# A change to a kernel

A Trainium2 kernel in Tile for eight cores. Each change is traced through the code before it is run; then its result is given, and at the end why.

## The inputs

From the reference program:

~~~python
D_MODEL = 1024
BATCH = 1
SEQ = 1024
DEPTH = 2
CTX_LEN = 256
GRID_W = 64
ROPE_THETA = 10000.0
NORM_EPS = 1e-6
RET_HEADS = 4
RET_DK = 32
RET_DV = 64
RET_CHUNK = 128
RET_WIDTH = RET_HEADS * RET_DV
MLA_HEADS = 8
MLA_Q_RANK = 384
MLA_KV_RANK = 256
MLA_NOPE = 64
MLA_ROPE = 32
MLA_DV = 64
MLA_SCALE = (MLA_NOPE + MLA_ROPE) ** -0.5
ATTN_BLOCK = 128
MLA_WIDTH = MLA_HEADS * MLA_DV
POOL_WINDOWS = (2, 4, 8, 16)
POOL_GROUP = 64
POOL_WIDTH = 4 * POOL_GROUP
MIX_WIDTH = RET_WIDTH + MLA_WIDTH + POOL_WIDTH
IN_SECTIONS = (RET_HEADS * RET_DK, RET_HEADS * RET_DK, RET_WIDTH, RET_WIDTH,
               MLA_Q_RANK, MLA_KV_RANK, MLA_ROPE, POOL_WIDTH)
IN_WIDTH = 2 * RET_HEADS * RET_DK + 2 * RET_WIDTH + MLA_Q_RANK + MLA_KV_RANK + MLA_ROPE + POOL_WIDTH
D_FF = 2816
CONV_WIDTH = 3
kernel_name = 'hybrid_ret_mla_pool_prefix_dit'
~~~

The reference program's inputs, by name, type and shape, before any split over the cores:

~~~text
x: bfloat16 [1, 1024, 1024]
c: bfloat16 [1, 1024]
ctx: bfloat16 [1, 256, 1024]
c_ctx: bfloat16 [1024]
w_mod: bfloat16 [2, 1024, 6144]
b_mod: bfloat16 [2, 6144]
norm1_g: bfloat16 [2, 1024]
w_in: bfloat16 [2, 1024, 1696]
ret_decay_f: bfloat16 [2, 4]
ret_decay_b: bfloat16 [2, 4]
mla_q_norm_g: bfloat16 [2, 384]
w_uq: bfloat16 [2, 384, 768]
mla_kv_norm_g: bfloat16 [2, 256]
w_ukv: bfloat16 [2, 256, 1024]
pool_w: bfloat16 [2, 4, 64, 64]
pool_scale: bfloat16 [2, 256]
w_out: bfloat16 [2, 1024, 1024]
norm2_g: bfloat16 [2, 1024]
w_up: bfloat16 [2, 1024, 5632]
conv_w: bfloat16 [2, 3, 5632]
conv_b: bfloat16 [2, 5632]
w_down: bfloat16 [2, 2816, 1024]
final_norm_g: bfloat16 [1024]
~~~

## The kernel

This version passes the check below. Parts that the changes do not touch are left out, as marked.

~~~python
import numpy as np
import ml_dtypes
import concourse.bass as bass
from concourse import mybir
from concourse.bass import ds
from concourse.libnrt import PhysicalAddress, get_dma_mask_from_physical, logical_to_physical_core_id
BF = mybir.dt.bfloat16
F32 = mybir.dt.float32
ALU = mybir.AluOpType
ACT = mybir.ActivationFunctionType
AX = mybir.AxisListType
GROUPS = [list(range(8))]
R8 = ("core_a", "core_b", "hbm")
P = 128
# ... lines 15 to 18 left out
NT = 160
# ... lines 20 to 43 left out
def _tables():
# ... lines 45 to 47 left out
    qc = np.zeros((P, 8, NT), np.float32)
# ... lines 49 to 55 left out
    for r in range(8):
        sl, sc = slice(128 * r, 128 * r + 128), slice(32 * r, 32 * r + 32)
# ... lines 58 to 60 left out
        hc = np.zeros((8, 16, 4, 32), np.float32)
        if r > 0:
            h[r - 1, 8:] = bl[:, 128 * r - 8:128 * r, sl].transpose(1, 0, 2)
            hc[r - 1, 8:] = bc[:, 32 * r - 8:32 * r, sc].transpose(1, 0, 2)
        if r < 7:
            h[r + 1, :8] = bl[:, 128 * r + 128:128 * r + 136, sl].transpose(1, 0, 2)
            hc[r + 1, :8] = bc[:, 32 * r + 32:32 * r + 40, sc].transpose(1, 0, 2)
        pb[r, :, 512:1024] = h.reshape(P, 512)
        pb[r, :, 1152:1280] = hc.reshape(P, 128)
# ... lines 70 to 107 left out
    cf[:, 547] = np.minimum(t, 31)
    for h in range(4):
        cf[32 * h:32 * h + 32, 548 + h] = 1
    cf[:, 552:556] = cf[:, 548:552] * KS
    return _bf(cb), cf, _bf(pb), pf
def kernel(tc, ins, outs):
    nc = tc.nc
    out = outs[0]
    V, A, G, T, S = nc.vector, nc.scalar, nc.gpsimd, nc.tensor, nc.sync
    cbn, cfn, pbn, pfn = _tables()
    cb_d, cf_d = nc.inline_tensor(cbn, name="cb_tab"), nc.inline_tensor(cfn, name="cf_tab")
    pb_d, pf_d = nc.inline_tensor(pbn, name="pb_tab"), nc.inline_tensor(pfn, name="pf_tab")
    pid = nc.partition_id()
    sb = tc.sbuf_pool(name="sb", bufs=1)
    wp = tc.sbuf_pool(name="wp", bufs=NB)
    ps = tc.tile_pool(name="ps", bufs=8, space=bass.MemoryType.PSUM)
    with sb as sb, wp as wp, ps as ps:
        def after(inst, first, sync=False):
            first = getattr(first, "ins", first)
            kind = mybir.DependencyClass.Sync if sync else mybir.DependencyClass.NoSync
# ... lines 128 to 135 stand in the diff
        st0 = tl([32, 128], BF, "st0")
        S.dma_start(out=st0[0:8, :], in_=ins["c"][0].rearrange("(a f) -> a f", f=128))
        S.dma_start(out=st0[8:16, :], in_=ins["c_ctx"].rearrange("(a f) -> a f", f=128))
        cb = tl([P, 1584], BF, "cb")
        G.dma_start(out=cb[:, 0:128], in_=cb_d[:, 0:128])
        cf = tl([P, 556], F32, "cf")
        G.dma_start(out=cf[:], in_=cf_d[:])
        lgr = tl([P, 2, 2, 4], BF, "lgr")
        for f, nm in enumerate(("ret_decay_f", "ret_decay_b")):
            A.dma_start(out=lgr[:, :, f, :], in_=ins[nm][:, :].partition_broadcast(P))
        wm0 = tl([P, 8, 256], BF, "wm0")
        S.dma_start(out=wm0[:], in_=ins["w_mod"][0].rearrange("(k p) n -> p k n", p=P)[:, :, ds(pid * 256, 256)])
        xin = tl([P, 1024], BF, "xin")
        xcin = tl([32, 1024], BF, "xcin")
        A.dma_start(out=xin[:], in_=ins["x"][0])
        A.dma_start(out=xcin[:], in_=ins["ctx"][0])
        off = {}
        stg = [tl([P, 128], BF, f"stg{i}") for i in range(4)]
        cur = [0]
        def stage(key, ap, per, eng):
            n = ap.shape[0]
# ... lines 157 to 159 left out
            while done < n:
                i, r = divmod(cur[0], P)
                m = min(n - done, P - r)
                d_ = eng.dma_start(out=stg[i][r:r + m, :], in_=ap[done:done + m, :])
                if eng is S:
# ... lines 165 to 186 left out
        def wdma(dst, src):
            i = S.dma_start(out=dst, in_=src)
# ... lines 189 to 193 left out
        def wdma2(dst, src):
            wdma(dst[:, 0:4], src[:, 0:4])
            wdma(dst[:, 4:8], src[:, 4:8])
        def wtile():
            return wp.tile([P, 8, 512], BF, name="w", tag="w", bufs=NB)
# ... lines 199 to 244 left out
        def load_ffn(l):
            w = ins["w_up"][l].rearrange("(k p) (ab n) -> p k ab n", p=P, ab=2)
            ups = []
            for c in range(11):
                t = wp.tile([P, 8, 2, 256], BF, name="w", tag="w", bufs=NB)
# ... lines 250 to 254 left out
            for c in range(6):
                t = wp.tile([P, 4, 1024], BF, name="w", tag="w", bufs=NB)
# ... lines 257 to 262 left out
        ident = cb[:, 0:128]
# ... lines 264 to 274 left out
        pt = pa([P, 16], BF)
        T.transpose(pt[:], st0[0:16, :], ident[0:16, 0:16])
        cr = tl([P, 16], F32, "cr")
        V.tensor_copy(cr[:], pt[:])
# ... lines 279 to 285 left out
        modT = [tl([P, 48, 2], F32, f"modT{l}") for l in range(2)]
        def mod_mm(dst, wt, m0, n):
            pm = pa([P, n, 2])
# ... lines 289 to 292 left out
            V.tensor_copy(dst, pm[:])
# ... lines 294 to 296 left out
        def gather(dst, src, pat, stream=None):
            with tc.collective(replica_groups=GROUPS, shared_outs=[dst], sems=1) as c:
                inc = c.remote_dma_broadcast_einops(dst, src, remote_sem=c.sems[0], repeat=pat)
                gate.append(c.last_trigger)
                c.wait_inc(c.sems[0], inc, acquire=[dst])
        def a2a(dst, src, pat, **kw):
            with tc.collective(replica_groups=GROUPS, shared_outs=[dst], sems=1) as c:
                inc = c.remote_dma_broadcast_einops(dst, src, remote_sem=c.sems[0], rearrange=pat, **kw)
                c.wait_inc(c.sems[0], inc, acquire=[dst])
        gather(mr0[:], ms0[:], "R p m a -> S p R m a")
        xT = tl([P, 8, NT], F32, "xT")
        for k in range(8):
            pt = pa([P, NT], BF)
            T.transpose(pt[:, 0:128], xin[:, 128 * k:128 * k + 128], ident)
            T.transpose(pt[:, 128:160], xcin[:, 128 * k:128 * k + 128], ident[0:32, 0:32])
            (V.tensor_copy if k % 2 else A.copy)(xT[:, k, :], pt[:])
# ... lines 313 to 315 left out
        vT = tl([P, 4, 128], F32, "vT")
        def vec_tile(i):
            n = (126, 128, 128, 120)[i]
            pt = pa([P, 128], BF)
            T.transpose(pt[:, 0:n], stg[i][0:n, :], ident[0:n, 0:n])
            V.tensor_copy(vT[:, i, 0:n], pt[:, 0:n])
        vf = vT[:].rearrange("p a b -> p (a b)")
        def vec(key, n):
            return vf[:, off[key]:off[key] + n]
        vec_tile(0)
        V.tensor_tensor(modT[0][:, 0:16, :], mr0[:].rearrange("p r m a -> p (r m) a"),
# ... lines 327 to 346 left out
        def decay_kd(l, step=2):
            if step != 1:
                kd = tl([P, 4, 4], F32, f"kd{l}")
                for i in range(4):
                    (G if l else V).tensor_scalar(kd[:, i, :], lgh[:, l, i % 2, :], cf[:, 544 + i:545 + i], None, ALU.mult)
                decs[l] = [kd]
            if step:
                A.activation(decs[l][0][:], decs[l][0][:], ACT.Exp)
# ... lines 355 to 364 left out
        def dec_tab(l):
            D, TF, TB, TC, co, rows = decs[l][1:7]
            for dst, r, n in zip((TF, TB, TC), rows, (128, 128, 32)):
                (G if l else V).tensor_tensor(dst[:], r[:, 0:n].unsqueeze(1).to_broadcast([P, 4, n]),
# ... lines 369 to 373 left out
        def dec_e(l, h):
            if h == 0:
                es[l] = sb.tile([P, 2, 4, 128], F32, name="dtmp", tag="W", bufs=1)
            if l:
                if h < 2:
                    G.tensor_tensor(es[l][:, h], cf[:, 128 * h:128 * h + 128].unsqueeze(1).to_broadcast([P, 4, 128]),
                                    lgh[:, l, h, :].unsqueeze(2).to_broadcast([P, 4, 128]), ALU.mult)
                elif h == 2:
                    G.tensor_tensor(es[l][:, 0], es[l][:, 0], es[l][:, 1], ALU.add)
                return
            es0 = es[l][:, 0]
            V.tensor_scalar(es0[:, h, :], cf[:, 0:128], lgh[:, l, 0, h:h + 1], None, ALU.mult)
            V.scalar_tensor_tensor(es0[:, h, :], cf[:, 128:256], lgh[:, l, 1, h:h + 1], es0[:, h, :], ALU.mult, ALU.add)
# ... lines 387 to 390 left out
        hT = tl([P, 8, NT], BF, "hT")
        h2e = tl([P, 8, 164], BF, "h2e")
        K_aug = sb.tile([97, 1280], BF, name="K_aug", tag="xin", bufs=1)
        Q_aug = sb.tile([97, 1280], BF, name="Q_aug", tag="xcin", bufs=1)
# ... lines 395 to 399 left out
        ckv_all = tl([P, 2, 8, NT], BF, "ckv_all")
        kr_all = tl([32, 8, NT], BF, "kr_all")
        ea = tl([P, 2, 256], BF, "ea")
        def rstd_from(dst, psum):
            A.activation(dst, psum, ACT.Ln, bias=epsc[0:dst.shape[0], :])
            A.activation(dst, dst, ACT.Exp, scale=-0.5)
        def warm(n, rhs=None):
            if rhs is None:
                rhs = last_sq[0][:, 0:4, 0:128]
            pw = pa([P, 4, 128])
            for _ in range(n):
                T.matmul(pw[:], lhsT=ident, rhs=rhs, start=True, stop=True)
        last_sq = [None]
        lctp = [None]
        def modnorm(n, a, sh, outap, he=None, keep=0):
            sq = tl([P, 8, NT], BF, "sq")
            last_sq[0] = sq
            for q_ in range(4):
                s_ = slice(2 * q_, 2 * q_ + 2)
                if q_ == 3 or (q_ == 1 and n > 128):
                    V.tensor_tensor(sq[:, s_, 0:n], xT[:, s_, 0:n], xT[:, s_, 0:n], ALU.mult)
                else:
                    i = A.activation(sq[:, s_, 0:n], xT[:, s_, 0:n], ACT.Square)
                    if lctp[0] is not None:
                        after(i, lctp[0])
            lctp[0] = None
            pn = pa([P, NT])
            for k in range(8):
                T.matmul(pn[:, 0:n], lhsT=ones[:, 0, :], rhs=sq[:, k, 0:n], start=(k == 0), stop=(k == 7))
            if keep:
                warm(keep)
            rs = tl([P, NT], F32, "rs")
            rstd_from(rs[:, 0:n], pn[:, 0:n])
            hl = None
            if he is not None:
                for c, cols in enumerate((slice(0, 128, 127), slice(128, 160, 31))):
# ... lines 436 to 443 left out
            def rest(trigger=None):
                xn = sb.tile([P, 8, NT], F32, name="xn", tag="yT", bufs=1)
                for q_ in range(4):
                    s_ = slice(2 * q_, 2 * q_ + 2)
                    i = (G if q_ == 3 and (he is None or n == 128) else V).tensor_tensor(xn[:, s_, 0:n], xT[:, s_, 0:n], rs[:, 0:n].unsqueeze(1).to_broadcast([P, 2, n]), ALU.mult)
                    if hl is not None:
# ... lines 450 to 455 left out
                if n > 128:
                    xcn = sb.tile([P, 8, 32], F32, name="xcn", tag="ctp", bufs=1)
                    for h_ in (slice(0, 4), slice(4, 8)):
                        c_ = xcn[:, h_, :]
                        i = G.tensor_tensor(c_, xn[:, h_, 128:n], a[:, h_, 1:2].to_broadcast([P, 4, n - 128]), ALU.mult)
                        if trigger is not None:
                            after(i, trigger)
                        G.tensor_tensor(outap(h_, 1), c_, sh[:, h_, 1:2].to_broadcast([P, 4, n - 128]), ALU.add)
                return lv, la_
            return rest
        def scale_vec(l, which, key):
            a = tl([P, 8, 2], F32, f"a{which}{l}")
            s0 = 8 if which == 1 else 32
            V.tensor_scalar_add(a[:], modT[l][:, s0:s0 + 8, :], 1.0)
            V.tensor_tensor(a[:], a[:], vec(f"{key}{l}", 8).unsqueeze(2).to_broadcast([P, 8, 2]), ALU.mult)
            return a
        def mixer(l, win, sm, last):
            nq = 128 if last else 160
            wa, wb, wc, wd = win
            wuq, wukv, wpl = sm
            ENG = mybir.EngineType
            Gst = sb.tile([P, 8, 4, 64], BF, name="Gst", tag="wm0", bufs=1)
            cq_all = tl([P, 3, 8, NT], BF, "cq_all")
            shared = [ckv_all[:], kr_all[:], cq_all[:], Gst[:], ea[:]]
# ... lines 480 to 486 stand in the diff
                    T.matmul(po, lhsT=wt[:, k, c0:c0 + m], rhs=hT[:, k, 0:n], start=(k == 0), stop=(k == 7))
            def lat_sum(pt, n, nt, onesi):
                sq = tl([P, 3, NT], BF, "lsq", 2)
                A.activation(sq[:, 0:nt, 0:n], pt[:, 0:nt, 0:n], ACT.Square)
                pn = pa([P, NT])
                def rest(gkey, dst):
                    for k in range(nt):
                        T.matmul(pn[:, 0:n], lhsT=ones[:, onesi, :], rhs=sq[:, k, 0:n], start=(k == 0), stop=(k == nt - 1))
                    rs = tl([P, NT], F32, "lrs", 2)
                    rstd_from(rs[:, 0:n], pn[:, 0:n])
                    gv = vec(gkey, nt)
                    for k in range(nt):
                        V.scalar_tensor_tensor(dst[:, k, 0:n], pt[:, k, 0:n], gv[:, k:k + 1], rs[:, 0:n], ALU.mult, ALU.mult)
                return rest
            ckv, cq, kr = tl([P, 2, NT], BF, "ckv"), tl([P, 3, NT], BF, "cq"), tl([32, NT], BF, "kr")
            qk, vt = tl([P, 256], BF, "qk"), tl([P, 256], BF, "vt")
            cft, kvc = tl([P, 6, 32], BF, "cft"), tl([32, 384], BF, "kvc")
            vc = kvc[:, 128:384]
            qkT = tl([P, 2, NT], BF, "qkT")
# ... lines 506 to 511 left out
            yB = sb.tile([P, 4, NT], BF, name="yB", tag="yT", bufs=1)
            yA = tl([P, 4, NT], BF, "yA")
            gt, ge = tl([P, 2, NT], F32, "gt"), tl([P, 2, NT], F32, "ge")
            qb = tl([P, 3, 4, NT], BF, "qb")
            def keys(lo, hi):
                pn = pa([64, 512])
# ... lines 518 to 521 left out
            def queries(r0, r1, c):
                ts_ = slice(128, 160) if c else slice(0, 128)
                qd = Qcv if c else Qv
                w_ = 32 if c else 128
                pq2 = pa([P, r1 - r0, w_])
# ... lines 527 to 534 left out
            def vals(lo, hi):
                pv = pa([P, 5, 64])
                for i in range(lo, hi):
                    for k in range(2):
                        lw = ckv_all[:, k, i, 0:128] if i < 8 else ccf[:, k, 128 * i - 1024:128 * i - 896]
                        T.matmul(pv[:, i - lo, :], lhsT=lw, rhs=wukv[:, k, 64:128], start=(k == 0), stop=(k == 1))
                A.copy(V_aug[:, lo:hi, 0:64], pv[:])
            gps = [None]
            def gate_in(m):
                if m == 0:
                    gps[0] = pa([P, 2, NT])
                proj(gps[0][:, m, 0:nq], wd, 128 * m, 128, nq)
            def gate_copy():
                A.copy(gt[:, :, 0:nq], gps[0][:, :, 0:nq])
                G.tensor_scalar(ge[:, :, 0:nq], gt[:, :, 0:nq], -80.0, None, ALU.max)
            def gate_exp(func=ACT.Exp):
                A.activation(ge[:, :, 0:nq], ge[:, :, 0:nq], func, scale=-1.0 if func is ACT.Exp else 1.0,
                             bias=onec[:] if func is ACT.Ln else 0.0)
            def gate_out():
                G.tensor_tensor(gt[:, :, 0:nq], gt[:, :, 0:nq], ge[:, :, 0:nq], ALU.mult)
            with tc.manual_schedule(engines={ENG.PE, ENG.DVE, ENG.Activation, ENG.Pool}):
                def row_max(qs_, pieces):
                    nms = tl([P, 4], F32, "nms", 4)
                    nm = tl([P, 1], BF, "nm", 4)
                    def chunk(i, lo, hi):
                        p1 = pb_([P, 512])
                        T.matmul(p1[:, 0:hi - lo], lhsT=Q_aug[0:96, qs_], rhs=K_aug[0:96, lo:hi], start=True, stop=True)
# ... lines 562 to 567 left out
                    def place():
                        pr = pa([P, 128])
                        T.matmul(pr[96:97, :], lhsT=nm[:], rhs=ident, start=True, stop=True, tile_position=(0, 96))
                        A.copy(Q_aug[96:97, qs_], pr[96:97, :])
                    return [lambda i=i, p=p: chunk(i, *p) for i, p in enumerate(pieces)], place
                tiles, cst = {}, {}
                def open_tile(r):
                    tiles[r] = row_max(slice(128 * r, 128 * r + 128), ((0, 512), (512, 1024), (1024, 1280)))
                    return tiles[r][0]
# ... lines 577 to 579 left out
                with tc.collective(replica_groups=GROUPS, shared_outs=shared, sems=3) as cc:
                    def send(dst, src, pat, sem):
                        return cc.remote_dma_broadcast_einops(dst, src, remote_sem=cc.sems[sem], repeat=pat)
                    warm(8 if l == 0 else 6)
# ... lines 584 to 586 left out
                    pk = pa([P, 2, NT])
# ... lines 588 to 590 left out
                    pkr = pa([64, NT])
                    for k in range(8):
                        T.matmul(pkr[:], lhsT=wkr[:, k, :], rhs=hT[:, k, :], start=(k == 0), stop=(k == 7))
                    if l == 0:
                        decay_kd(0)
                    V.tensor_copy(wuq[:, :, 96:112], wuq[:, :, 80:96])
                    V.tensor_copy(wuq[:, :, 112:128], wuq[:, :, 64:80])
                    kt1, kt2 = tl([32, NT], F32, "kt1"), tl([32, NT], F32, "kt2")
# ... lines 599 to 607 left out
                    pq = pa([P, 3, NT])
# ... lines 609 to 618 left out
                    if l == 0:
                        load_mod2()
                        for h in range(4):
                            dec_e(0, h)
# ... lines 623 to 629 left out
                    pl_ = pa([P, 512])
                    for k in range(8):
                        T.matmul(pl_[:], lhsT=hT[:, k, 0:128], rhs=wc[:, k, :], start=(k == 0), stop=(k == 7))
                    m0 = 1 if last else 0
                    pcf = pa([P, 4, 32])
                    for m in range(m0, 4):
                        for k in range(8):
                            T.matmul(pcf[:, m, :], lhsT=wc[:, k, 128 * m:128 * m + 128], rhs=hT[:, k, 128:160], start=(k == 0), stop=(k == 7))
# ... lines 638 to 641 left out
                    cosb = pf[:, 0:16].unsqueeze(1).to_broadcast([P, 16, 16])
                    sinb = pf[:, 16:32].unsqueeze(1).to_broadcast([P, 8, 16])
                    V.tensor_tensor(rt1[:].rearrange("p g b f -> p (g b) f"), src.rearrange("p g b f -> p (g b) f"), cosb, ALU.mult)
                    V.tensor_tensor(rt2[:, :, 0, :], src[:, :, 1, :], sinb, ALU.mult)
                    V.tensor_tensor(rt2[:, :, 1, :], src[:, :, 0, :], sinb, ALU.mult)
                    qkv4 = qk[:].rearrange("p (g b f) -> p g b f", g=8, b=2)
                    V.tensor_tensor(qkv4[:, :, 0, :], rt1[:, :, 0, :], rt2[:, :, 0, :], ALU.subtract)
                    V.tensor_tensor(qkv4[:, :, 1, :], rt1[:, :, 1, :], rt2[:, :, 1, :], ALU.add)
                    A.copy(vt[:], pl_[:, 256:512])
                    A.copy(cft[:, m0:4], pcf[:, m0:4])
                    if not last:
                        A.copy(qkT[:, :, 128:160], pcf[:, 0:2])
                    kd = decs[l][0]
                    kw, kwc = tl([P, 2, 128], BF, "kw"), tl([32, 2, 128], BF, "kwc")
                    for f in range(2):
                        G.tensor_tensor(kw[:, f, :].rearrange("p (h d) -> p h d", h=4), qk[:, 128:256].rearrange("p (h d) -> p h d", h=4),
                                        kd[:, f, :].unsqueeze(2).to_broadcast([P, 4, 32]), ALU.mult)
                    keys(0, 512)
                    keys(512, 1024)
                    keys(1024, 1280)
# ... lines 662 to 679 stand in the diff
                    A.copy(qkT[:, :, 0:128], ptr[:])
                    ptc = pa([32, 5, 128], BF)
                    for m in range(1, nm_):
                        T.transpose(ptc[:, m - 1, :], cft[:, m, :], ident)
                    A.copy(kvc[:].rearrange("p (m f) -> p m f", m=3), ptc[:, 0:3])
                    if not last:
                        A.copy(xc[:].rearrange("p (m f) -> p m f", m=2), ptc[:, 3:5])
# ... lines 687 to 709 stand in the diff
                            hs = slice(32 * h, 32 * h + 32)
                            for f in range(2):
                                T.matmul(pst[hs, 2 * i + f, :], lhsT=kk[:, f, hs], rhs=vv[:, 64 * h:64 * h + 64], start=True, stop=True,
# ... lines 713 to 730 stand in the diff
                    for i, t_ in enumerate((TQ, TF, TB)):
                        G.tensor_tensor(qb[:, i, :, 0:128], qTb, t_[:], ALU.mult)
                    if not last:
                        qTc = qkT[:, 0, 128:160].unsqueeze(1).to_broadcast([P, 4, 32])
                        for i, t_ in enumerate((TQ[:, :, 0:32], TF[:, :, 0:32], TC[:])):
                            G.tensor_tensor(qb[:, i, :, 128:160], qTc, t_, ALU.mult)
                    cc.wait_inc(cc.sems[2], i2, acquire=[Gst[:], ea[:]])
                Ss = AD = ADc = pO = dT = pS = pd = None
                def ret_scores():
                    nonlocal AD, ADc
                    pA = pa([P, 4, 128])
                    T.matmul(pA[:], lhsT=qkT[:, 1, 0:128], rhs=qb[:, 0, :, 0:128], start=True, stop=True)
                    AD = tl([P, 4, 128], BF, "AD")
                    V.tensor_tensor(AD[:], pA[:], D[:], ALU.mult)
                    if not last:
                        pA2 = pa([32, 4, 32])
                        T.matmul(pA2[:], lhsT=qkT[:, 1, 128:160], rhs=qb[:, 0, :, 128:160], start=True, stop=True)
                        ADc = tl([32, 4, 32], BF, "ADc")
                        V.tensor_tensor(ADc[:], pA2[:], D[0:32, :, 0:32], ALU.mult)
                nk = 2 if last else 4
# ... lines 751 to 762 left out
                def ret_prefix(part):
                    nonlocal Ss, pS
                    if part == 0:
                        pS = pa([P, 4, 64])
                        Ss = tl([P, 4, 64], BF, "Ss")
                    o = slice(2, 4) if part == 2 else slice(0, 2)
                    if part < 2 or not last:
                        for r in range(8):
                            T.matmul(pS[:, o, :], lhsT=ident, rhs=W[:, r, 2 * part:2 * part + 2, :], start=(part == 0 and r == 0),
# ... lines 772 to 774 left out
                def ret_sum(heads_):
                    nonlocal pO
                    pO = pa([P, 2, NT])
                    parts = [(h, slice((h % 2) * 64, (h % 2) * 64 + 64), (0, (h % 2) * 64)) for h in range(4)]
                    seq = []
                    for h, o, tp in parts:
                        po, hs = pO[o, h // 2, 0:128], slice(64 * h, 64 * h + 64)
                        seq += [(po, vt[:, hs], AD[:, h, :], tp), (po, Ss[:, 0, :], qb[:, 1, h, 0:128], tp), (po, Ss[:, 1, :], qb[:, 2, h, 0:128], tp)]
                        if not last:
                            po = pO[o, h // 2, 128:160]
                            seq += [(po, Ss[:, 2, :], qb[:, 1, h, 128:160], tp), (po, Ss[:, 3, :], qb[:, 2, h, 128:160], tp)]
                    if not last:
                        for h, o, tp in parts:
                            seq.append((pO[o, h // 2, 128:160], vc[:, 64 * h:64 * h + 64], ADc[:, h, :], tp))
                    halves(seq)
                osq, ors = tl([P, 2, NT], BF, "osq"), tl([P, 2, NT], F32, "ors")
                def ret_sq():
                    A.activation(osq[:, :, 0:nq], pO[:, :, 0:nq], ACT.Square)
                def ret_norm():
                    pn2 = pa([P, 2, NT])
# ... lines 795 to 797 left out
                def ret_out():
                    V.tensor_tensor(ors[:, :, 0:nq], ors[:, :, 0:nq], gt[:, :, 0:nq], ALU.mult)
                    V.tensor_tensor(yB[:, 0:2, 0:nq], pO[:, :, 0:nq], ors[:, :, 0:nq], ALU.mult)
                def pool_in(gs_):
                    nonlocal dT
                    pd = pa([P, 2, NT])
                    parts = [(g, slice((g % 2) * 64, (g % 2) * 64 + 64), (0, (g % 2) * 64), slice(64 * g, 64 * g + 64)) for g in range(4)]
                    seq = []
                    for g, o, tp, gs in parts:
                        seq.append((pd[o, g // 2, 0:128], xp[:, gs], pb[:, 128 * g:128 * g + 128], tp))
                        seq.append((pd[o, g // 2, 0:128], ea[:, 0, gs], pb[:, 512 + 128 * g:640 + 128 * g], tp))
                        if not last:
                            seq.append((pd[o, g // 2, 128:160], ea[:, 1, gs], pb[:, 1152 + 32 * g:1184 + 32 * g], tp))
                    if not last:
                        for g, o, tp, gs in parts:
                            seq.append((pd[o, g // 2, 128:160], xc[:, gs], pb[0:32, 1024 + 32 * g:1056 + 32 * g], tp))
                    halves(seq)
                    dT = tl([P, 2, NT], BF, "dT")
                    A.copy(dT[:, :, 0:nq], pd[:, :, 0:nq])
                def pool_out():
                    py = pa([P, 2, NT])
                    for i in range(2):
                        T.matmul(py[:, i, 0:nq], lhsT=wpl[:, i, :], rhs=dT[:, i, 0:nq], start=True, stop=True)
                    for i in range(2):
                        A.activation(yB[:, 2 + i, 0:nq], py[:, i, 0:nq], ACT.Copy, scale=vec(f"pl{l}", 2)[:, i:i + 1])
# ... lines 823 to 832 stand in the diff
                            pts[kp] = tl([P, 2, 256], BF, "pT", 4)
# ... lines 834 to 840 stand in the diff
                                        kt = 2 * kp + i
                                        T.matmul(pts["pv"][:, qi, :], lhsT=pts[kp][:, i, 128 * qi:128 * qi + 128], rhs=V_aug[:, kt, 0:65],
                                                 start=(kt == 0 and qi == 0), stop=(kt == 9), skip_group_check=True)
                                return
                            for i in range(2):
                                n_ = 2 * kp + i
                                T.matmul(pts["pv"][:], lhsT=V_aug[:, kts[n_], :], rhs=pts[kp][:, i, :],
                                         start=(n_ == 0), stop=(n_ == len(kts) - 1))
                        def recip():
                            pts["rc"] = tl([64, 256], F32, "rc", 2)
                            A.activation(pts["rc"][:], pts["pv"][64:128, :], ACT.Ln)
                            A.activation(pts["rc"][:], pts["rc"][:], ACT.Exp, scale=-1.0)
                        def norm(g):
                            rcl = tl([P, 2], F32, "rcl", 2)
                            V.reciprocal(rcl[:], pts["pv"][:, :, 64])
                            V.tensor_tensor(ysend[:, 2 * g:2 * g + 2, :], pts["pv"][:, :, 0:64], rcl[:].unsqueeze(2).to_broadcast([P, 2, 64]), ALU.mult)
                        def finish():
                            V.tensor_tensor(dst, pts["pv"][0:64, :], pts["rc"][:], ALU.mult)
                        return scores, values, recip, finish, norm
                    def mod_send():
                        return cc.remote_dma_broadcast_einops(mr1[:], ms1[:], remote_sem=cc.sems[2], repeat="R p m a -> S p R m a")
# ... lines 862 to 868 stand in the diff
                        def ctx_send():
                            hc[3]()
                            cst["inc"] = cc.remote_dma_broadcast_einops(ycr[:], ycs[:], remote_sem=cc.sems[1],
                                                                        rearrange="R (a p) S t -> S (R p) a t", sizes={"a": 4})
                    plan, first = {}, {}
                    def at(t, *ops):
                        plan.setdefault(t, []).extend(ops)
                    for j in range(3, 18):
                        t = (j - 3) * 14 // 15
                        first[t] = first.get(t, []) + [chunks[j]]
                        if j % 3 == 2:
                            at(t + 1, tiles[j // 3 + 2][1])
# ... lines 881 to 890 stand in the diff
                    at(12, gate_exp)
                    at(13, gate_out)
                    at(5, lambda: pool_in((0, 1)))
                    at(7, pool_out)
                    for i in range(3):
                        at(8 + i, lambda i=i: ret_prefix(i))
                    if not last:
# ... lines 898 to 913 stand in the diff
                        if m == 0:
# ... lines 915 to 926 stand in the diff
                            heads[t // 5][0](t % 5)
                        if t >= 2:
                            g = (t - 2) // 5
                            heads[g][1]((t - 2) % 5)
                            if (t - 2) % 5 == 4:
                                heads[g][4](g)
# ... lines 933 to 946 stand in the diff
                        G.tensor_copy(yA[:, :, 128:160], ycr[:])
# ... lines 948 to 954 stand in the diff
                if not last:
                    mod_add(modT[0][:, 16:48, :], mr1, "bm0", 16, 4)
                if l == 0:
                    dec_end(1)
                for m in range(8):
                    for k in range(4):
                        T.matmul(op[m][:, 0:nq], lhsT=wo[0][:, k, 128 * m:128 * m + 128], rhs=yA[:, k, 0:nq], start=False, stop=(k == 3),
                                 skip_group_check=True)
                ctp = tl([P, 8, 32], F32, "ctp")
                for ms in ((0, 1), (2,), (3,), (4,), (5,), (6,), (7,)):
                    for m in ms:
                        V.scalar_tensor_tensor(xT[:, m, 0:128], op[m][:, 0:128], modT[l][:, 16 + m, 0:1], xT[:, m, 0:128], ALU.mult, ALU.add)
                    if not last:
                        for m in ms:
                            lctp[0] = A.activation(ctp[:, m, :], op[m][:, 128:160], ACT.Copy, scale=modT[l][:, 16 + m, 1:2])
                if not last:
                    for m in (0, 4):
                        V.tensor_tensor(xT[:, m:m + 4, 128:160], xT[:, m:m + 4, 128:160], ctp[:, m:m + 4, :], ALU.add)
                if l == 0:
                    mod_rest_mm()
        def layer(l, win, sm, last):
            nq = 128 if last else 160
            mixer(l, win, sm, last)
            a2 = scale_vec(l, 2, "n2")
            he = tl([P, 8, 4], BF, "he")
            norm_rest = modnorm(nq, a2, modT[l][:, 24:32, :], lambda k, c: h2e[:, k, 131:163] if c else h2e[:, k, 1:129], he, 8 if l == 0 else 6)
            with tc.collective(replica_groups=GROUPS, shared_outs=[HB[:]] + ([mr2[:]] if l == 0 else []), sems=2 if l == 0 else 1) as cc:
                i0 = cc.remote_dma_broadcast_einops(HB[:, 1:9], he[:], remote_sem=cc.sems[0], repeat="R p k e -> S p R k e")
                ends = norm_rest(cc.last_trigger)
# ... lines 984 to 987 left out
            if l == 0:
                mod_add(modT[1][:], mr2, "bm1", 0, 6)
            V.tensor_copy(h2e[:, :, 0:1], HB[:, ds(pid, 1), :, 1:2].rearrange("p o k e -> p (o k) e"))
            lastc = V.tensor_copy(h2e[:, :, 129:130], HB[:, ds(pid + 2, 1), :, 0:1].rearrange("p o k e -> p (o k) e"))
            if not last:
                V.tensor_copy(h2e[:, :, 130:131], HB[:, ds(pid, 1), :, 3:4].rearrange("p o k e -> p (o k) e"))
                lastc = V.tensor_copy(h2e[:, :, 163:164], HB[:, ds(pid + 2, 1), :, 2:3].rearrange("p o k e -> p (o k) e"))
            ne_ = 130 if last else 164
            no = ne_ - 2
            after(A.preload_act_table_set("silu_and_others"), ends[1])
            ups, dns = ffns[l]
            act = sb.tile([P, 22, 162], BF, name="act", tag="cq_all", bufs=1)
            cbv = vec(f"cb{l}", 44)
            cwv = [vec(f"cw{3 * l + k}", 44) for k in range(3)]
            for j in range(22):
                wt = ups[j // 2]
                cv = []
                for ab in range(2):
                    pu = (pb_ if (2 * j + ab) % 8 in (2, 5, 7) else pa)([P, 164])
# ... lines 1007 to 1018 left out
            if last:
                pts = [pb_([P, 4, 128], BF) for _ in range(2)]
                pn = pb_([P, 1])
            for m in range(8):
                po = pa([P, 162])
# ... lines 1024 to 1026 left out
                V.scalar_tensor_tensor(xT[:, m, 0:128], po[:, 0:128], modT[l][:, 40 + m, 0:1], xT[:, m, 0:128], ALU.mult, ALU.add)
                if last:
                    if m == 0:
                        ym = sb.tile([P, 8, 128], BF, name="ym", tag="hT", bufs=1)
                        sqm = sb.tile([P, 8, 128], BF, name="sqm", tag="sq", bufs=1)
                    A.activation(ym[:, m, :], xT[:, m, 0:128], ACT.Copy, scale=vec("fn0", 8)[:, m:m + 1])
                    V.tensor_tensor(sqm[:, m, :], xT[:, m, 0:128], xT[:, m, 0:128], ALU.mult)
                else:
                    V.scalar_tensor_tensor(xT[:, m, 128:160], po[:, 130:162], modT[l][:, 40 + m, 1:2], xT[:, m, 128:160], ALU.mult, ALU.add)
            after(A.preload_act_table_set("natural_log_exp_and_others"), lsilu)
            if last:
                for m in range(8):
                    T.transpose(pts[m // 4][:, m % 4, :], ym[:, m, :], ident)
                for m in range(8):
                    T.matmul(pn[:], lhsT=sqm[:, m, :], rhs=ones[:, 0, 0:1], start=(m == 0), stop=(m == 7), skip_group_check=True)
                return pts, pn
# ... lines 1043 to 1061 left out
        def mod_rest_mm():
            pm = pa([P, 6, 2])
# ... lines 1064 to 1068 left out
        def mod_add(dst, src, key, m0, n):
            V.tensor_tensor(dst.rearrange("p (r m) a -> p r m a", r=8), src[:],
                            vec(key, 48)[:, m0:m0 + 8 * n].rearrange("p (r m) -> p r m", r=8).unsqueeze(3).to_broadcast([P, 8, n, 2]), ALU.add)
        layer(0, wins[0], sms[0], False)
        pts, pn = layer(1, wins[1], sms[1], True)
        rs = tl([P, 1], F32, "rsf")
        rstd_from(rs[:], pn[:])
        ob = [sb.tile([P, 512], BF, name=f"ob{i}", tag=("xcin", "xin")[i], bufs=1) for i in range(2)]
        oall = [ffns[1][0][7 + i][:].rearrange("p r a b -> p r (a b)") for i in range(2)]
        A.activation(ob[0][:], pts[0][:].rearrange("p a b -> p (a b)"), ACT.Copy, scale=rs[:, 0:1])
        V.tensor_scalar(ob[1][:], pts[1][:].rearrange("p a b -> p (a b)"), rs[:, 0:1], None, ALU.mult)
        with tc.collective(replica_groups=GROUPS, shared_outs=oall, sems=2) as cc:
            for arm in tc.SwitchCoreId([mybir.EngineType.Pool]):
# ... lines 1082 to 1087 left out
                dst = PhysicalAddress.from_phys(phys(0))
                for i in range(2):
                    cc.remote_dma(oall[i][:, rank, :], ob[i][:], remote_sem=cc.sems[i], pid=dst.pnc, routing_id=dst.rid,
# ... lines 1091 to 1096 left out
~~~

## The check

Each version is built for the chip and then run in the instruction-level simulator with its race detector on. The run must end, and the outputs must be finite and agree with the reference within bounds. A version can fail by a data race, a semaphore race, a deadlock, NaN or inf, wrong values, a read of memory that it has not written, or a refusal by the build. The simulator fills memory that was never written with NaN and refuses most reads of bytes that still belong to an earlier tile. Tile gives a tile its slot at its first write; tiles of one tag take their slots in the order in which the code first writes them, while other ready work may be reordered; a deadlock over slots is found when the kernel is built.

## Change 1, to the kernel above

~~~diff
--- before.py
+++ after.py
@@ -128,8 +128,12 @@
             tc.add_manual_dep(inst.ins, first.name, mybir.DependencyInfo(kind, mybir.DependencyReason.DATA), reason="order")
         def tl(shape, dt, name, bufs=None):
             return sb.tile(shape, dt, name=name, tag=name, bufs=bufs or 1)
-        def pa(shape, dt=F32):
-            return ps.tile(shape, dt, name="pa", tag="a", bufs=5)
+        turn = [0, False]
+        def pa(shape, dt=F32, tag=None):
+            if tag is None:
+                tag = "a" if turn[1] else "asasv"[turn[0] % 5]
+                turn[0] += not turn[1]
+            return ps.tile(shape, dt, name="pa", tag=tag, bufs={"a": 2, "s": 2, "v": 1}[tag])
         def pb_(shape, dt=F32):
             return ps.tile(shape, dt, name="pb_", tag="b", bufs=3)
         A.preload_act_table_set("natural_log_exp_and_others")
@@ -480,7 +484,7 @@
             if l == 0:
                 decay_prelim()
             a1 = scale_vec(l, 1, "n1")
-            ends = modnorm(160, a1, modT[l][:, 0:8, :], lambda k, c: hT[:, k, 128 * c:128 + 32 * c])()
+            ends = modnorm(160, a1, modT[l][:, 0:8, :], lambda k, c: hT[:, k, 128 * c:128 + 32 * c], keep=7 if l else 0)()
             wkr = tl([P, 8, 64], BF, "wkr")
             def proj(po, wt, c0, m, n):
                 for k in range(8):
@@ -662,18 +666,21 @@
                     queries(0, 4, 0)
                     queries(4, 8, 0)
                     run(open_tile(0))
+                    t1 = open_tile(1)
+                    ne = 1 if last else 2
+                    nm_ = 4 if last else 6
                     pp = pa([P, 256])
                     for k in range(8):
                         T.matmul(pp[:], lhsT=hT[:, k, 0:128], rhs=wd[:, k, 256:512], start=(k == 0), stop=(k == 7))
                     A.copy(xp[:], pp[:])
-                    ne = 1 if last else 2
-                    nm_ = 4 if last else 6
                     if not last:
                         pcx = pa([P, 2, 32])
                         for m in range(2):
                             for k in range(8):
                                 T.matmul(pcx[:, m, :], lhsT=wd[:, k, 256 + 128 * m:384 + 128 * m], rhs=hT[:, k, 128:160], start=(k == 0), stop=(k == 7))
                         A.copy(cft[:, 4:6], pcx[:])
+                    t1[0]()
+                    t1[1]()
                     ptr = pa([P, 2, 128], BF)
                     T.transpose(ptr[:, 0, :], qk[:, 0:128], ident)
                     T.transpose(ptr[:, 1, :], qk[:, 128:256], ident)
@@ -687,23 +694,19 @@
                     for f in range(2):
                         G.tensor_tensor(kwc[:, f, :].rearrange("p (h d) -> p h d", h=4), kvc[:, 0:128].rearrange("p (h d) -> p h d", h=4),
                                         kd[0:32, 2 + f, :].unsqueeze(2).to_broadcast([32, 4, 32]), ALU.mult)
-                    t1 = open_tile(1)
-                    t1[0]()
-                    if last:
-                        gate_in(0)
+                    t1[2]()
+                    tiles[0][1]()
+                    vals(0, 5)
+                    chunks = []
+                    for r in range(2, 8):
+                        chunks += open_tile(r)
+                    chunks[0]()
                     pe = pa([16, 2, 256])
                     T.matmul(pe[:, 0, :], lhsT=sel, rhs=xp[:], start=True, stop=True)
                     if not last:
                         T.matmul(pe[:, 1, :], lhsT=selc, rhs=xc[:], start=True, stop=True)
                     A.copy(ed[:, 0:ne], pe[:, 0:ne])
                     i2 = send(ea[:, 0:ne, :], ed[:, 0:ne, :], "R p a f -> S (R p) a f", 2)
-                    t1[1]()
-                    vals(0, 5)
-                    t1[2]()
-                    tiles[0][1]()
-                    if last:
-                        gate_in(1)
-                        gate_copy()
                     pst = pa([P, 4, 64])
                     for i, (kk, vv) in enumerate(((kw, vt), (kwc, vc))):
                         for h in range(4):
@@ -713,18 +716,14 @@
                                          tile_position=(0, 32 * h))
                     A.copy(st[:], pst[:])
                     i2 += send(Gst[:], st[:], "R p a f -> S p R a f", 2)
+                    chunks[1]()
+                    tiles[1][1]()
                     vals(5, 10)
                     if l == 0:
                         gate.append(cc.last_trigger)
                         load_rest()
-                    chunks = []
-                    for r in range(2, 8):
-                        chunks += open_tile(r)
-                    chunks[0]()
-                    chunks[1]()
                     if l == 0:
                         mod_mm(ms1[:], wms[1], 0, 4)
-                    tiles[1][1]()
                     chunks[2]()
                     D, TF, TB, TC, co = decs[l][1:6]
                     qTb = qkT[:, 0, 0:128].unsqueeze(1).to_broadcast([P, 4, 128])
@@ -823,10 +822,11 @@
                 ycr = tl([P, 4, 32], BF, "ycr")
                 ysend, yr = tl([P, 8, 64], BF, "ysend"), tl([P, 8, 64], BF, "yr")
                 with tc.collective(replica_groups=GROUPS, shared_outs=[yr[:]] + ([] if last else [ycr[:]]) + ([] if last or l else [mr1[:]]), sems=1 if last else 3) as cc:
-                    def attend(qs_, kts, dst):
+                    pvt = [None]
+                    def attend(qs_, kts, dst, slot=None):
                         pts = {}
                         def scores(kp):
-                            p2 = pa([P, 2, 256])
+                            p2 = pa([P, 2, 256], tag="s")
                             for i in range(2):
                                 kt = kts[2 * kp + i]
                                 T.matmul(p2[:, i, :], lhsT=K_aug[:, 128 * kt:128 * kt + 128], rhs=Q_aug[:, qs_], start=True, stop=True)
@@ -834,7 +834,12 @@
                             A.activation(pts[kp][:], p2[:], ACT.Exp, scale=SCALE)
                         def values(kp):
                             if kp == 0:
-                                pts["pv"] = pa([P, 256] if dst is not None else [P, 2, 65])
+                                if dst is not None:
+                                    pts["pv"] = pa([P, 256])
+                                elif slot == 0:
+                                    pvt[0] = pa([P, 3, 2, 65], tag="v")
+                                if dst is None:
+                                    pts["pv"] = pvt[0][:, slot % 3]
                             if dst is None:
                                 for i in range(2):
                                     for qi in range(2):
@@ -862,7 +867,8 @@
                     if l == 0:
                         cst["mod"] = mod_send()
                     weigh()
-                    heads = [attend(slice(256 * g, 256 * g + 256), list(range(10)), None) for g in range(4)]
+                    turn[1] = True
+                    heads = [attend(slice(256 * g, 256 * g + 256), list(range(10)), None, g) for g in range(4)]
                     if not last:
                         ycs = tl([64, 8, 32], BF, "ycs")
                         hc = attend(slice(1024, 1280), [8, 9], ycs[:].rearrange("p s t -> p (s t)"))
@@ -881,10 +887,9 @@
                     at(1, tiles[2][1])
                     if not last:
                         at(1, lambda: queries(0, 8, 1))
-                    if not last:
-                        at(1, lambda: gate_in(0))
-                        at(2, lambda: gate_in(1))
-                        at(3, gate_copy)
+                    at(1, lambda: gate_in(0))
+                    at(2, lambda: gate_in(1))
+                    at(3, gate_copy)
                     at(4, ret_scores)
                     at(10, gate_exp)
                     at(11, lambda: gate_exp(ACT.Ln))
@@ -898,16 +903,16 @@
                         ct = [row_max(slice(1024 + 128 * j, 1152 + 128 * j), ((1024, 1280),)) for j in range(2)]
                         at(10, *ct[0][0], *ct[1][0])
                         at(11, ct[0][1], ct[1][1])
-                        at(13, lambda: hc[0](0))
-                        at(15, lambda: hc[1](0), hc[2])
-                        at(16, ctx_send)
-                    at(12, lambda: ret_sum((0, 1)), ret_sq)
-                    at(14, ret_norm)
-                    at(16, ret_out)
+                        at(12, lambda: hc[0](0))
+                        at(13, lambda: hc[1](0), hc[2])
+                        at(14, ctx_send)
+                    at(14, lambda: ret_sum((0, 1)), ret_sq)
+                    at(15, ret_norm)
+                    at(17, ret_out)
                     if l == 0:
-                        at(13, lambda: decay_kd(1, 0))
+                        at(14, lambda: decay_kd(1, 0))
                         for h in range(4):
-                            at(13, lambda h=h: dec_e(1, h))
+                            at(14, lambda h=h: dec_e(1, h))
                     wo = wouts[l]
                     op = [None] * 8
                     def out_part(m):
@@ -915,12 +920,12 @@
                             b_ = pb_([P, 2, NT])
                             op[0], op[1] = b_[:, 0, :], b_[:, 1, :]
                         elif m > 1:
-                            op[m] = (pb_ if m < 4 else pa)([P, NT])
+                            op[m] = pb_([P, NT]) if m < 4 else pa([P, NT], tag="as"[m % 2])
                         for n_, k in enumerate((6, 7, 4, 5)):
                             T.matmul(op[m][:, 0:nq], lhsT=wo[1][:, k - 4, 128 * m:128 * m + 128], rhs=yB[:, k - 4, 0:nq],
                                      start=(n_ == 0 and m != 1), stop=False, skip_group_check=True)
                     for m in range(4):
-                        at(18 + m if m else 17, lambda m=m: out_part(m))
+                        at(18 + m if m else 18, lambda m=m: out_part(m))
                     for t in range(22):
                         run(first.get(t, []))
                         if t < 20:
@@ -933,14 +938,22 @@
                         run(plan.get(t, []))
                     i0 = cc.remote_dma_broadcast_einops(yr[:], ysend[:], remote_sem=cc.sems[0], rearrange="R p S f -> S p R f")
                     if l == 0:
-                        for i in range(1, 4):
-                            vec_tile(i)
                         decay_kd(1, 1)
                         dec_rows(1)
                         dec_tab(1)
                     for m in range(4, 8):
                         out_part(m)
-                    warm(4)
+                    if l == 0:
+                        pt = pa([P, 3, 128], BF, tag="v")
+                        for i in range(1, 4):
+                            n = (126, 128, 128, 120)[i]
+                            T.transpose(pt[:, i - 1, 0:n], stg[i][0:n, :], ident[0:n, 0:n])
+                        V.tensor_copy(vT[:, 1:3, :], pt[:, 0:2])
+                        V.tensor_copy(vT[:, 3, 0:120], pt[:, 2, 0:120])
+                    pw = pa([P, 4, 128], tag="v")
+                    for _ in range(2 if l == 0 else 4):
+                        T.matmul(pw[:], lhsT=ident, rhs=last_sq[0][:, 0:4, 0:128], start=True, stop=True)
+                    turn[1] = False
                     if not last:
                         cc.wait_inc(cc.sems[2], cst["mod"], acquire=[mr1[:]])
                         cc.wait_inc(cc.sems[1], cst["inc"], acquire=[ycr[:]])
@@ -948,7 +961,7 @@
                     cc.wait_inc(cc.sems[0], i0, acquire=[yr[:]])
                 yr2 = tl([P, 4, 8, 16], BF, "yr2")
                 V.tensor_copy(yr2[:], yr[:].rearrange("p r (a f) -> p a r f", a=4))
-                ptm = pa([P, 4, 128], BF)
+                ptm = pa([P, 4, 128], BF, tag="v")
                 for a_ in range(4):
                     T.transpose(ptm[:, a_, :], yr2[:, a_].rearrange("p r f -> p (r f)"), ident)
                 V.tensor_copy(yA[:, :, 0:128], ptm[:])
~~~

### Trace

1. Hunks, in order.
 - `pa`: the single PSUM tag "a" (5 bufs) becomes tags a (2), s (2) and v (1), rotated by `"asasv"[turn[0] % 5]`, or always "a" while `turn[1]` is true.
 - First `modnorm` of the mixer: `keep=7` in layer 1.
 - Projection phase: tile 1's `row_max` chunks move earlier; `ne` and `nm_` move up.
 - Edge/state phase: `vals(0, 5)`, `place` of tiles 0 and 1, and `chunks[0..1]` move; the layer 1 gate calls go.
 - `attend`: scores use tag s; the four heads share one v tile `[P, 3, 2, 65]` through `slot % 3`.
 - `turn[1] = True` after `weigh()`; heads receive slots 0 to 3.
 - Plan: gate in both layers at 1 to 3; context head at 12 to 14; `ret_sum` 14, `ret_norm` 15, `ret_out` 17; layer 1 decay at 14; `out_part(0)` at 18.
 - `out_part(4..7)` use tags a, s, a, s.
 - Tail: `vec_tile(1..3)` becomes one v tile written after `out_part`; warm matmuls use a v tile; `ptm` uses v.

2. PSUM space. a 2 + s 2 + v 1 + b 3 = 8 banks, the whole memory. Largest tiles: `p2` is 2*256*4 = 2048 B, one bank; `pvt` is 3*2*65*4 = 1560 B; the new `pt` is 3*128*2 = 768 B. All fit.

3. Can the fixed rotation deadlock where five free-pool slots did not? In rotation a tile needs at worst the tile five calls earlier to be free. In the first collective the calls are `warm`'s pw, `pk`, a `lat_sum` pn, `pkr`, `pq`, a second pn, then `pl_`, `pcf`. The second pn falls on pw's place, and pw has no reader. `pl_` falls on `pk`, `pcf` on the first pn. The lines that finish `pk` and `pkr` (599 to 629) are left out, but they precede `pl_` in the code; the `lat_sum` results feed the gathered latents that `keys(0, 512)` reads later. After that `keys`, `queries`, `pp`, `pcx`, `ptr`, `ptc`, `vals`, `pe`, `pst` and `place` are each followed at once by their copy where printed. No printed tile outlives five calls.

4. The moved row maxima. `t1[0]()` reads `Q_aug[0:96, 128:256]` and K_aug 0:512; `queries(0, 4, 0)`, `queries(4, 8, 0)` and all three `keys` come before. `t1[2]()` precedes `tiles[1][1]`, so `nm` of tile 1 is complete when placed. `tiles[0][1]` follows `run(open_tile(0))`. `chunks` is built before its first call; chunks 0, 1, 2 still run before the attend phase, so `range(3, 18)` misses none. `nms`/`nm` have 4 slots: here tiles 0, 1, then 1, 2 are open. At t = 11 the open ones are tiles 6, 7 and two context tiles: exactly 4. Closed.

5. `vals(0, 5)` now precedes the edge send. It reads `ckv_all[:, k, i]` and `wukv`; `keys(0, 512)`, earlier still, works from the gathered latents and the tiles go on to `V_aug[:, lo:hi, 0:64]`. Neither `ea` nor `Gst` is touched, and `wait_inc(cc.sems[2], i2, ...)` remains after both sends, with the same two increments summed into `i2`.

6. Shared v tile. Values run head after head: t = 2..6 head 0, 7..11 head 1, 12..16 head 2, 17..21 head 3. `start=(kt == 0 and qi == 0)` clears written-bits over the whole 2 KiB bank, as the Trainium skill's PSUM page states. Does that spoil another head? At t = 7 head 0 has had its last matmul and `heads[g][4](g)` reads it at the end of t = 6; the clear leaves data in place. Within a head, qi = 1 at kt = 0 finds a clear bit and overwrites; kt = 1..9 accumulate. Head 3 returns to region 0, read by `norm(0)` fifteen trips earlier.

7. Does `norm(g)` on VectorE collide with head g+1's matmuls in the same bank? All three regions are views of one tile, and same-bank accesses by two engines within a tensor are serialised. The shape `pvt[0][:, slot % 3]` is [P, 2, 65], which the later `[:, qi, :]` and `[:, :, 64]` fit. The context head takes the `dst is not None` branch and never needs pvt. Closed.

8. Tag a during attend, two slots, PE order fixed by the manual schedule.
 - t = 1: `pr`, `pq2`, then gps stays until t = 3; t = 2 adds only one `pr`.
 - t = 4: pA and pA2, each read by a multiply emitted directly after.
 - t = 5: `pr`, `pd`; t = 7: `py`.
 - t = 8..10: pS holds one; `pr` at 8 takes the other and precedes it.
 - t = 11: three `pr` in turn, each copied.
 - t = 13: context pv holds one. t = 14: list order is tile 7's `pr`, `ctx_send` (its `hc[3]()` frees pv), then `ret_sum`'s pO. Had pO preceded `ctx_send`, only slots for pv and pO would be in use anyway.
 - t = 15: pn2 beside pO; both done by `ret_out` at 17.
 - After the loop: op[4], op[6] in a; op[5], op[7] in s, after the last scores at t = 19.
No trip needs a third.

9. pT has 4 slots. At t = 13: head trips 11, 12, 13 and the context head make four; `values` for 11 then frees one, and `hc[1](0)` frees the context's. At 14 only 12, 13, 14 are open. The context scores at 12 follow the context `place` at 11 and `queries(0, 8, 1)` at 1.

10. Tag b: the last chunks run at t = 13 or before; `out_part(0)`, (2), (3) take three b slots at 18, 20, 21. `ret_out` at 17 writes `yB[:, 0:2]` and `pool_out` at 7 writes the rest, before `out_part(0)` at 18.

11. Layer 1's gate now reads `wd` at t = 1, 2, so that weight slot frees later. The first weights wanted after it that could queue behind it are `wo` at t = 18; PE reaches t = 2 without them, so no cycle. `gate_copy` at 3 precedes `gate_exp` at 10, Ln at 11, Exp at 12 and `gate_out` at 13. `dec_e(1, h)` takes tag W at t = 14, after `ret_prefix` last reads W at 10.

12. Tail on tag v: `pvt` is freed by `norm(3)` at t = 21; then `pt`, `pw`, `ptm`. `pt[:, 0:2]` is written in full (128 and 128 columns), `pt[:, 2, 0:120]` matches n = 120; the unwritten 8 columns are not read. Who reads vT parts 1 to 3 first? `scale_vec(l, 2, "n2")`, behind the mixer, comes afterwards; `pool_out`'s "pl0" read at t = 7 precedes both the old and new site, and is of part 0. The body of `dec_rows` is left out; the printed `decay_kd` and `dec_tab` take lgh, cf and row tables, not vec. Four op tiles hold a and s fully, yet `pt`, `pw` and `ptm` name v, and `turn[1] = False` comes with no printed `pa` rotation before the op tiles are consumed; `mod_rest_mm` is after them.

13. FFN: `pu` uses pb_ at 2, 5, 7 of each eight and pa at five, matching 3 and 5 slots. `keep=7` adds a pw beside pn: two live tiles, no reader for pw, `last_sq[0]` already written.

14. Nothing found. The riskiest new access is the shared `pvt` bank, closed by head order and `heads[g][4](g)` preceding the next head's start; the remaining doubt is a slot cycle in the lines left out. The forecast is a pass.

Verdict before the run: it passes the check (chance of passing: 80 in 100).

### Result

The version passed the check.

## Why change 1 passed

A near version deadlocked:

~~~text
concourse.bass_interp.DeadlockException: Deadlock detected!
Tile pa_1245 (needed by I-1246, InstMatmult from kernel.py::795) is waiting for a slot of tag 'a' of pool 'ps' (bufs=2); all of that tag's slots are held by pa_1204, pa_1239.
Tile w_757 (needed by I-758, InstDMACopy from kernel.py::192) is waiting for a slot of tag 'w' (without tag= or offset=, a tile's tag is its name) of pool 'wp' (bufs=10); all of that tag's slots are held by w_465, w_466, w_715, w_716, w_727, w_732, w_737, w_742, w_747, w_752.
If the tiles on a line above must be live at the same time, raise bufs= for their tag or give some of them another tag.
[cut]
~~~

From that version to this one:

~~~diff
--- before.py
+++ after.py
@@ -904,14 +904,14 @@
                         at(10, *ct[0][0], *ct[1][0])
                         at(11, ct[0][1], ct[1][1])
-                        at(13, lambda: hc[0](0))
-                        at(15, lambda: hc[1](0), hc[2])
-                        at(16, ctx_send)
+                        at(12, lambda: hc[0](0))
+                        at(13, lambda: hc[1](0), hc[2])
+                        at(14, ctx_send)
                     at(14, lambda: ret_sum((0, 1)), ret_sq)
                     at(15, ret_norm)
                     at(17, ret_out)
                     if l == 0:
-                        at(13, lambda: decay_kd(1, 0))
+                        at(14, lambda: decay_kd(1, 0))
                         for h in range(4):
-                            at(13, lambda h=h: dec_e(1, h))
+                            at(14, lambda h=h: dec_e(1, h))
                     wo = wouts[l]
                     op = [None] * 8
@@ -947,6 +947,8 @@
                         pt = pa([P, 3, 128], BF, tag="v")
                         for i in range(1, 4):
-                            T.transpose(pt[:, i - 1, :], stg[i][:], ident)
-                        V.tensor_copy(vT[:, 1:4, :], pt[:])
+                            n = (126, 128, 128, 120)[i]
+                            T.transpose(pt[:, i - 1, 0:n], stg[i][0:n, :], ident[0:n, 0:n])
+                        V.tensor_copy(vT[:, 1:3, :], pt[:, 0:2])
+                        V.tensor_copy(vT[:, 3, 0:120], pt[:, 2, 0:120])
                     pw = pa([P, 4, 128], tag="v")
                     for _ in range(2 if l == 0 else 4):
~~~

The tightest place is tag `a` in the attend loop. After `turn[1] = True`, every `pa` call without a tag uses its two slots, while the code fixes PE's order.

In layer 0 the context head's `pts["pv"]` (`pa([P, 256])`) lives until `hc[3]()` inside `ctx_send`, and `pO` lives until `ret_out` at 17. `ret_norm` at 15 also needs `pn2`.

This version has `at(13, lambda: hc[1](0), hc[2])` and `at(14, ctx_send)`. The latter is appended before `ret_sum` at 14, so pv is finished with before `pn2` is wanted.

The near version had `at(15, lambda: hc[1](0), hc[2])` and `at(16, ctx_send)`. At 15, pv and `pO` filled both slots, and `pn2` came next. The message agrees: `pa_1245`, needed by I-1246, waits for tag `a`, held by `pa_1204` and `pa_1239`. Line 795 of that version falls in the body of `ret_norm`, so `pa_1245` is `pn2`; by the plan's order the holders are `pO`, from 14, and pv, from 15. The other lines that differ, the context head's `hc[0](0)`, the layer 1 decay and the tail's `pt`, take no tile of tag `a`.

`finish` could not slip ahead. At 16, VectorE has `norm(2)` before it, and `norm(2)` needs value matmuls that PE issues after `ret_norm`. The `w` tile in the message is likely queued behind the same stop.

The deciding rule comes from the code's two slots and the message: a tile waits until a holder of its tag is released.

The trace in hindsight. The forecast was right. Step 8 decided it: pv at 13, `ctx_send` before `pO` at 14, then "pn2 beside pO" at 15. One number is false. Step 6 says region 0 was "read by `norm(0)` fifteen trips earlier"; `norm(0)` runs at t = 6 and head 3's first values at t = 17, so it is eleven, and the conclusion stands. Step 2's list of the largest tiles is also incomplete: `pw` on tag `v` is 4*128*4 = 2048 B, more than `pvt`, but it still fits one bank. Steps 3, 11 and 12 rested partly on left-out lines: the finish of `pk` and `pkr`, the weight loads behind the gate's `wd`, and the body of `dec_rows`. The pass settles the closing doubt about a slot cycle in unseen lines for this build; it settles nothing about a chip.

To carry over. When PSUM tiles move to a tag with two slots under a manual schedule, list for each trip which tiles of that tag are still awaiting their last reader, including an accumulator read several trips later, and check that no third is requested before a release that the engines' fixed order can reach.
